# A change to a kernel

A Trainium2 kernel in raw Bass. Each change is traced through the code before it is run; then its result is given, and at the end why.

## The inputs

From the reference program:

~~~python
D_MODEL = 1024
BATCH = 1
SEQ = 256
DEPTH = 1
HEAD_DIM = 64
GRID_W = 64
NA_HEADS = 8
NA_KH = 8
NA_KW = 16
DIL_CONFIGS = ((128, 1), (512, 4), (2048, 16))
DIL_HEADS_PER_GROUP = 4
DIL_HEADS = DIL_HEADS_PER_GROUP * len(DIL_CONFIGS)
DIL_QBLOCK = 64
ROT_DIM = HEAD_DIM // 4
ROPE_THETA = 500000.0
D_FF = -(-8 * D_MODEL // (3 * 256)) * 256
EPS = 1e-6
NEG_INF = -1e30
WA = NA_HEADS * HEAD_DIM
WB = DIL_HEADS * HEAD_DIM
WB_OUT = DIL_HEADS_PER_GROUP * HEAD_DIM
W_IN = 3 * WA + 3 * WB + 2 * D_MODEL
f32 = jnp.float32
DEPTH_2 = 2
D_FF_2 = 2816
CONV_K = 4
SSM_EXPAND = 2
SSM_INNER = SSM_EXPAND * D_MODEL
SSM_HEAD_DIM = 64
SSM_HEADS = SSM_INNER // SSM_HEAD_DIM
SSM_GROUPS = 4
SSM_STATE = 128
SSM_CONV_DIM = SSM_INNER + 2 * SSM_GROUPS * SSM_STATE
SSM_CHUNK = 128
DN_HEADS = 8
DN_HEAD_K = 128
DN_HEAD_V = 128
DN_K_DIM = DN_HEADS * DN_HEAD_K
DN_V_DIM = DN_HEADS * DN_HEAD_V
DN_CONV_DIM = 2 * DN_K_DIM + DN_V_DIM
DN_CHUNK = 64
IN_DIM = sum(IN_SPLIT_SIZES)
def setup_inputs(seed=0):
    out = dict(first_inputs(seed))
    for name, value in second_inputs(seed + 1).items():
        if name != "x":
            out[name + "_2"] = value
    return out
def setup_inputs(seed=0):
    import zlib
    import numpy as np
    out = dict(_drawn_inputs(seed))
    spreads = {}
    factors = {'g_norm1': 8.0,
     'b_gate': 8.0,
     'g_qa': 8.0,
     'g_ka': 8.0,
     'g_qb': 8.0,
     'g_kb': 8.0,
     'rpb': 8.0,
     'ffn1_norm_2': 4.05,
     'ssm_conv_b_2': 3.076,
     'ssm_norm_2': 19.801,
     'dn_norm_2': 30.022,
     'ffn2_norm_2': 5.681,
     'final_norm_2': 8.712,
     'g_norm2': 3.449}
    for name, (base, spread) in spreads.items():
        noise = np.random.default_rng([zlib.crc32(name.encode()), seed]).standard_normal(out[name].shape)
        drawn = base * np.exp(spread * noise) if base else spread * noise
        out[name] = __import__('jax').numpy.asarray(drawn.astype(out[name].dtype))
    for name, factor in factors.items():
        out[name] = (out[name] * factor).astype(out[name].dtype)
    return out
~~~

## The kernel

This version passes the check below. Parts that the changes do not touch are left out, as marked.

~~~python
import concourse.bass as bass
from concourse import mybir
from contextlib import ExitStack
import numpy as np
F32 = mybir.dt.float32
F32R = mybir.dt.float32r
ACT = mybir.ActivationFunctionType
ALU = mybir.AluOpType
AX = mybir.AxisListType
P = 128
S = 256
D = 1024
KT = D // P
# ... lines 14 to 24 left out
UNITS = NA_UNITS + DIL_UNITS
XBC_TILES, QKV_TILES, ZS_TILES, ZD_TILES = 24, 24, 16, 8
CONV_TILES = XBC_TILES + QKV_TILES
B_TILE, C_TILE = 16, 20
GROUPS = 4
SSM_HEADS = 32
DN_HEADS = 8
# ... lines 32 to 39 left out
FFN_PANELS = 3 * HID_PAIRS
Q_WIDE1 = 0
Q_V = Q_WIDE1 + B1_WIDE
# ... lines 43 to 45 left out
Q_LAYERS = Q_FFN0 + FFN_PANELS
L_CONV = CONV_TILES // 2
L_ZS, L_ZD, L_GATES = ZS_TILES // 2, ZD_TILES // 2, KT
L_WIDE = L_CONV + L_ZS + L_ZD + L_GATES
L_PROJ, L_WOUT = 12, 4
LQ_FFN1 = 0
LQ_WIDE = LQ_FFN1 + FFN_PANELS
LQ_PROJ = LQ_WIDE + L_WIDE
LQ_WOUT = LQ_PROJ + L_PROJ
LQ_FFN2 = LQ_WOUT + L_WOUT
L_PANELS = LQ_FFN2 + FFN_PANELS
# ... lines 57 to 60 left out
WIDE0 = B1_WIDE + B1_V
def columns(sizes):
    at, out = 0, {}
# ... lines 64 to 67 left out
PACK1, PACK1_N = columns([("c", 8), ("b_ada", 48), ("g1", 8), ("g2", 8), ("b_gate", 16), ("final", 8),
                          ("g_qa", 1), ("g_ka", 1), ("g_qb", 1), ("g_kb", 1)])
PACK2, PACK2_N = columns([("ffn1", 8), ("mix", 8), ("ffn2", 8), ("conv_w", 4 * CONV_TILES), ("conv_b", CONV_TILES),
# ... lines 71 to 76 stand in the diff
DVE_B1, DVE_LAYER = 256, 512
def build_program(nc, w_stream, ada_stream, x_t, pack1, pack2, consts, ropes, na_bias, out_t):
    with ExitStack() as ctx:
        def sb(name, shape):
            return ctx.enter_context(nc.sbuf_tensor(name, shape, F32))
        def sem(name):
            return ctx.enter_context(nc.semaphore(name))
        ARENA_N = CONV_TILES * S + 10752
        ARENA = sb("ARENA", [P, ARENA_N])
# ... lines 86 to 90 left out
        SQ = sb("SQ", [P, KT * S])
# ... lines 92 to 96 left out
        RMS = sb("RMS", [P, 512])
        RSTD = sb("RSTD", [P, 512])
        PK1 = sb("PK1", [P, PACK1_N])
        PK2 = sb("PK2", [P, PACK2_N])
# ... lines 101 to 107 stand in the diff
        taken = [0]
        def region(n):
            taken[0] += n
            assert taken[0] <= ARENA_N, taken
            return ARENA[:, taken[0] - n:taken[0]]
# ... lines 113 to 125 left out
        NMAX = region(2 * UNITS)
# ... lines 127 to 140 left out
        CONV = region(CONV_TILES * S).rearrange("p (t n) -> p t n", t=CONV_TILES)
        TMP_AT = taken[0]
        QKV = CONV[:, XBC_TILES:, :]
        ZD = CONV[:, B_TILE:B_TILE + ZD_TILES, :]
        GT = QKV[:, DN_HEADS:DN_HEADS + 2 * KT, :]
        CACC = ARENA[:, TMP_AT:TMP_AT + 1024].rearrange("p (b t n) -> p b t n", b=2, t=2)
        SMX = sb("SMX", [P, 8, 2 * SMALL])
# ... lines 148 to 164 left out
        BTOK = region(512)
        SEG = region(2 * 512).rearrange("p (b n) -> p b n", b=2)
# ... lines 167 to 173 stand in the diff
        KBG = region(1024)
        KDEC = region(1024)
# ... lines 176 to 181 left out
        DEC = region(1024)
        DCY = region(1024)
# ... lines 184 to 191 stand in the diff
        hi_ready, lo_ready = sem("hi_ready"), sem("lo_ready")
        panel_used = sem("panel_used")
# ... lines 194 to 199 left out
        branch_hi, branch_lo = sem("branch_hi"), sem("branch_lo")
# ... lines 201 to 207 left out
        wide_free = sem("wide_free")
# ... lines 209 to 232 left out
        y_done, y_taken, yg_ready, ysq_ready, yss_done, yrms_ready, ys_ready = (
            sem("y_done"), sem("y_taken"), sem("yg_ready"), sem("ysq_ready"), sem("yss_done"), sem("yrms_ready"),
# ... lines 235 to 240 stand in the diff
        strict_ready, incl_ready, mt_ready, aqk_ready, qd_ready = (
            sem("strict_ready"), sem("incl_ready"), sem("mt_ready"), sem("aqk_ready"), sem("qd_ready"))
# ... lines 243 to 247 left out
        osq_ready, oss_done, orms_ready, yd_ready = (
            sem("osq_ready"), sem("oss_done"), sem("orms_ready"), sem("yd_ready"))
        def con(name):
            return CON[:, CONSTS[name][0]:CONSTS[name][1]]
# ... lines 252 to 255 left out
        def pk2(name, i=0, n=1):
            return PK2[:, PACK2[name][0] + i:PACK2[name][0] + i + n]
        def tiles(x, t):
            return x.rearrange("p (t n) -> p t n", t=t)
# ... lines 260 to 283 left out
        def _(pool):
# ... lines 285 to 291 left out
            def ada_sum(r, b):
                pool.wait_ge(ada2_loaded[b], 16 * r + 16)
                src, done = tiles(ADA2[:, b, :], KT), 8 * r + 4 * b
# ... lines 295 to 337 left out
        def _(pe):
# ... lines 339 to 341 left out
            def product(out, left, right, start, stop, **kw):
                (lh, ll), (rh, rl) = left, right
                nc.tensor.matmul(out, lh, rh, start=start, stop=False, **kw)
                nc.tensor.matmul(out, lh, rl, start=False, stop=False, **kw)
                return nc.tensor.matmul(out, ll, rh, start=False, stop=stop, **kw)
            def both(parts, f):
                return f(parts[0]), f(parts[1])
            def u_parts(k):
                return UH[:, k, :], UL[:, k, :]
            def norm(n, fill):
                for k in range(KT // 2):
                    pe.wait_ge(squares_ready, KT // 2 * n + k + 1)
                    for e in range(2):
                        mm = nc.tensor.matmul(bank[4][:, 0:S], MEAN_D[:, :], SQ[:, (2 * k + e) * S:(2 * k + e + 1) * S],
                                              start=(k + e == 0), stop=(k == KT // 2 - 1 and e == 1))
                mm.then_inc(sumsq_ready, 1)
# ... lines 358 to 370 stand in the diff
                        src = both(panel(q + e, rr), lambda x: tiles(x, KT))
                        for half in range(2):
                            for k in range(KT):
                                mm = product(bank[4 + 2 * par + half][:, e * S:(e + 1) * S],
                                             both(src, lambda x: x[:, k, half * P:(half + 1) * P]), u_parts(k),
                                             start=(k == 0), stop=(k == KT - 1))
                        mm.then_inc(panel_used, 1)
                def down(i, q, rr, par, first=False, last=False):
                    src = panel(q, rr)
# ... lines 380 to 387 left out
                    mm.then_inc(panel_used, 1)
# ... lines 389 to 411 left out
            for c in range(B1_V):
                src = both(panel(Q_V + c), lambda x: tiles(x, KT))
# ... lines 414 to 520 left out
            with pe.Fori(0, LAYERS) as l:
# ... lines 522 to 558 left out
                    mm = nc.tensor.transpose(bank[7][:, g * P:(g + 1) * P], CONV[:, B_TILE + g, 0:P], con("ident"))
# ... lines 560 to 583 left out
                def scan_out(i):
# ... lines 585 to 588 left out
                    if i % 2 == 0 and m >= 2:
                        pe.wait_ge(y_taken, 8 * l + m - 1)
# ... lines 591 to 599 left out
                decay_rows(0)
                for i in range(16):
                    if i + 1 < 16:
# ... lines 603 to 632 stand in the diff
                                                     con("ident"))
                        mm.then_inc(kv_done, 1)
                    for b in range(2):
                        n = 4 * l + 2 * t + b
                        if 2 * t + b >= 1:
                            pe.wait_ge(mt_ready, n)
                            pe.wait_ge(aqk_ready, n)
# ... lines 640 to 645 left out
                            nc.tensor.matmul(bank[7][:, at], BETA[:, t, h:h + 1].to_broadcast([P, P]), con("ident"),
                                             start=True, stop=True)
# ... lines 648 to 650 left out
                    for v in range(LEVELS):
                        k = (2 * l + t) * LEVELS + v
                        kc = (2 * l + t) * (LEVELS - 1) + v - 1
                        for b in range(2):
# ... lines 655 to 657 left out
                            for e in range(4):
                                at = slice(512 * b + e * P, 512 * b + (e + 1) * P)
# ... lines 660 to 665 stand in the diff
                                at, to = slice(512 * b + e * P, 512 * b + (e + 1) * P), slice(e * P, (e + 1) * P)
                                if v < LEVELS - 1:
# ... lines 668 to 673 stand in the diff
                            at = slice(512 * b + e * P, 512 * b + (e + 1) * P)
                            mm = nc.tensor.matmul(bank[b][:, e * P:(e + 1) * P], KBG[:, at], TT[:, at],
# ... lines 676 to 678 left out
                    for c in range(2):
# ... lines 680 to 683 left out
                        for b in range(2):
                            for e in range(4):
                                h = 4 * b + e
                                to = bank[2 + b][rows, e * P:(e + 1) * P]
# ... lines 688 to 697 left out
                        for h in range(DN_HEADS):
                            to = bank[6][:, h * 64:(h + 1) * 64]
# ... lines 700 to 705 left out
                        for b in range(2 if cg < 3 else 0):
                            for e in range(4):
                                at = slice(512 * b + e * P, 512 * b + (e + 1) * P)
# ... lines 709 to 722 stand in the diff
                    for half in range(2):
                        src = both(panel(Q_LAYERS + LQ_PROJ + 3 * c + half, rounds), lambda x: tiles(x, KT))
                        for e in range(2):
                            for k in range(KT):
                                mm = product(bank[c % 2 * 2][:, e * S:(e + 1) * S],
                                             both(src, lambda x: x[:, k, e * P:(e + 1) * P]),
                                             both((YSH, YSL), lambda x: x[:, half * KT + k, :]),
# ... lines 730 to 735 stand in the diff
                            mm = product(bank[c % 2 * 2 + 1][:, e * S:(e + 1) * S],
                                         both(src, lambda x: x[:, k, e * P:(e + 1) * P]),
                                         (YDH[:, k, :], YDL[:, k, :]), start=(k == 0), stop=(k == KT - 1))
                    mm.then_inc(panel_used, 1)
# ... lines 740 to 744 left out
        def _(act):
            act.dma_start(PK1[:, :], pack1).then_inc(pack1_loaded, 16)
            act.dma_start(H[:, :, :], x_t).then_inc(x_loaded, 16)
            act.sem_inc(wide_free, 2)
            act.sem_inc(conv_ready, 2)
            act.wait_ge(pack1_loaded, 16)
            nc.scalar.activation(CACT[:, :], pk1("c", 0, 8), ACT.Silu).then_inc(c_ready, 1)
            def split(q, rounds=0):
                act.wait_ge(panel_loaded[q % RING], 16 * (q // RING + 1) + 16 * (ROUND // RING) * rounds)
                if q >= PARTS:
                    act.wait_ge(panel_used, q - PARTS + 1 + ROUND * rounds)
                nc.scalar.activation(HI[:, q % PARTS, :], ring[:, q % RING, :], ACT.Copy).then_inc(hi_ready, 1)
            def fill_high(f, counter, before):
                for k in range(KT // 2):
                    act.wait_ge(counter, before(k))
                    nc.scalar.activation(UH[:, 2 * k:2 * k + 2, :], U[:, 2 * k:2 * k + 2, :],
                                         ACT.Copy).then_inc(uh_ready, 1)
# ... lines 762 to 857 left out
            with act.Fori(0, LAYERS) as l:
                used0 = Q_LAYERS + L_PANELS * l
                rounds = L_ROUNDS * l
                fill = FILL_LAYER + 4 * l
                def ahead(q):
                    split(Q_LAYERS + q + PARTS, rounds)
# ... lines 864 to 880 left out
                def conv_in(j, b):
                    act.wait_ge(panel_used, used0 + LQ_WIDE + j + 1)
                    act.wait_ge(conv_step, 192 * l + 8 * j + 8)
                    nc.scalar.activation(XPAD[:, b, :, 3:S + 3], tiles(bank[4 + b][:, :], 2),
                                         ACT.Copy).then_inc(wide_free, 1)
# ... lines 886 to 899 left out
                nc.scalar.activation(BTOK[:, :], bank[7][:, :], ACT.Copy).then_inc(btok_copied, 1)
                for g in range(GROUPS):
                    act.wait_ge(state_done, 4 * l + g + 1)
                    nc.scalar.activation(STATE[:, g * 512:(g + 1) * 512], bank[g][:, :], ACT.Copy).then_inc(state_copied, 1)
                for i in range(16):
# ... lines 905 to 910 left out
                    nc.scalar.activation(SEG[:, i % 2, :], SEG[:, i % 2, :], ACT.Exp).then_inc(decay_ready, 1)
                def group_rms(g):
                    act.wait_ge(yss_done, 4 * l + g + 1)
                    if g >= 2:
                        act.wait_ge(ys_ready, 4 * l + g - 1)
                    nc.scalar.activation(RMS[:, g % 2 * S:g % 2 * S + S], bank[g][:, 0:S], ACT.Sqrt,
                                         bias=EPST[:, :]).then_inc(yrms_ready, 1)
                def group_squares(g):
                    act.wait_ge(yg_ready, 8 * l + 2 * g + 2)
                    if g >= 2:
# ... lines 921 to 956 stand in the diff
                        act.wait_ge(gseg_taken, n + 1)
                        if 2 * t + b >= 1:
# ... lines 959 to 963 left out
                    for v in range(1, LEVELS):
                        k = (2 * l + t) * LEVELS + v
                        for b in range(2):
# ... lines 967 to 972 stand in the diff
                                             scale=-1.0).then_inc(wt_copied, 1)
                    for c in range(2):
                        cg, rows = 2 * t + c, slice(64 * c, 64 * c + 64)
                        for b in range(2):
                            act.wait_ge(vn_done, 8 * l + 2 * cg + b + 1)
                            nc.scalar.activation(VN[rows, 512 * b:512 * b + 512], bank[2 + b][rows, :],
                                                 ACT.Copy).then_inc(vn_copied, 1)
                act.wait_ge(o_copied, 4 * l + 4)
# ... lines 981 to 1001 stand in the diff
                                         ACT.Copy).then_inc(uh_ready, 1)
                for j in range(L_PROJ):
                    ahead(LQ_PROJ + j)
# ... lines 1005 to 1013 left out
        def _(dve):
            base, count = [0], [0]
            def step(ins):
                ins.then_inc(dve_done, 1)
                count[0] += 1
                return count[0]
            def need(number):
                dve.wait_ge(dve_done, base[0] + number)
            def pad(total):
                assert count[0] <= total, count
                need(count[0])
                dve.sem_inc(dve_done, total - count[0])
# ... lines 1026 to 1032 stand in the diff
            dve.sem_inc(conv_step, 16)
            def split(q, rounds=0):
                dve.wait_ge(hi_ready, q + 1 + ROUND * rounds)
# ... lines 1036 to 1042 left out
            def norm(n, fill, gain, shift=None):
                dve.wait_ge(rms_ready, n + 1)
                need(step(nc.vector.reciprocal(RSTD[:, 0:S], RMS[:, 0:S])))
                for k in range(KT):
                    ins = nc.vector.scalar_tensor_tensor(U[:, k, :], H[:, k, :], gain[:, k:k + 1], RSTD[:, 0:S],
# ... lines 1048 to 1083 left out
            def residual(j, src, scale):
# ... lines 1085 to 1088 left out
                for e in range(2):
                    ins = nc.vector.scalar_tensor_tensor(H[:, 2 * j + e, :], src[:, e * S:(e + 1) * S],
# ... lines 1091 to 1095 left out
            for i in range(ADA_FIRST):
                dve.wait_ge(ada1_loaded[i], 16)
                src = tiles(ADA1[:, i, :], KT)
                for k in range(KT):
# ... lines 1100 to 1102 left out
                    else:
                        dve.wait_ge(ada1_step, KT * i + k)
                        ins = nc.vector.scalar_tensor_tensor(out, src[:, k, :], c, out, ALU.mult, ALU.add)
# ... lines 1106 to 1218 left out
            with dve.Fori(0, LAYERS) as l:
# ... lines 1220 to 1224 left out
                def ahead(q):
                    split(Q_LAYERS + q + PARTS, rounds)
# ... lines 1227 to 1261 left out
                with dve.Fori(0, L_CONV // ROUND) as r:
                    for i in range(ROUND):
# ... lines 1264 to 1268 left out
                        for tap in (3, 2, 1, 0):
                            for e2 in range(2):
                                acc, src = CACC[:, b, e2, :], XPAD[:, b, e2, tap:tap + S]
# ... lines 1272 to 1274 left out
                                else:
                                    dve.wait_ge(conv_step, steps + 2 * (3 - tap) + e2 - 1)
                                    ins = nc.vector.scalar_tensor_tensor(acc, src, wt, acc, ALU.mult, ALU.add)
# ... lines 1278 to 1302 left out
                def segment(i):
# ... lines 1304 to 1309 left out
                    nc.vector.tensor_scalar(SEG[:, i % 2, :], SEG[:, i % 2, :], 0.0, None, ALU.min).then_inc(seg_ready, 1)
                def mix(i):
# ... lines 1312 to 1317 left out
                    if t == 1:
                        dve.wait_ge(row_exp_ready, 8 * l + i - 7)
                        nc.vector.tensor_tensor(tiles(CDEC[:, i % 2, :], 4), tiles(CDEC[:, i % 2, :], 4),
                                                each(CONV[:, C_TILE + g, P:2 * P], 4), ALU.mult).then_inc(cdec_ready, 1)
                def scan_out(m):
# ... lines 1323 to 1325 left out
                    for e2 in range(4):
                        x_ = CONV[:, 4 * g + e2, tok]
                        ins = nc.vector.scalar_tensor_tensor(x_, x_, pk2("ssm_d", 4 * g + e2),
                                                             bank[2 + m % 2][:, e2 * P:(e2 + 1) * P], ALU.mult, ALU.add)
                    ins.then_inc(y_taken, 1)
                segment(0)
                for i in range(16):
                    if i + 1 < 16:
                        segment(i + 1)
                    mix(i)
# ... lines 1336 to 1350 stand in the diff
                    for e2 in range(4):
                        x_ = CONV[:, 4 * g + e2, :]
# ... lines 1353 to 1364 stand in the diff
                        b = m_ % 2
                        at, hs = slice(512 * b, 512 * b + 512), slice(4 * b, 4 * b + 4)
                        dve.wait_ge(kv_done, 8 * l + 4 * t + m_ + 1)
                        src = tiles(bank[m_][:, :], 4)
# ... lines 1369 to 1375 left out
                    def gseg(b):
# ... lines 1377 to 1381 left out
                        nc.vector.tensor_scalar(DCY[:, at], DCY[:, at], 0.0, None, ALU.min).then_inc(gseg_ready, 1)
# ... lines 1383 to 1385 left out
                    def weights(b):
                        n, at = 4 * l + 2 * t + b, slice(512 * b, 512 * b + 512)
                        dve.wait_ge(incl_ready, n + 1)
                        nc.vector.tensor_tensor(AQK[:, at], bank[5][:, :], DCY[:, at], ALU.mult).then_inc(aqk_ready, 1)
# ... lines 1390 to 1395 left out
                    for v in range(LEVELS):
                        k = (2 * l + t) * LEVELS + v
                        kc = (2 * l + t) * (LEVELS - 1) + v - 1
                        for b in range(2):
                            at = slice(512 * b, 512 * b + 512)
                            if v == 0:
                                dve.wait_ge(inv_u_done, 2 * k + b + 1)
                                nc.vector.tensor_tensor(tiles(TI[:, at], 4), each(con("ident"), 4),
                                                        tiles(bank[b][:, :], 4), ALU.subtract)
                                nc.vector.tensor_tensor(tiles(TT[:, at], 4), each(con("ident"), 4),
                                                        tiles(CS[:, at], 4), ALU.subtract).then_inc(inv_ready, 1)
                                continue
                            dve.wait_ge(inv_ready, 2 * k + b - 1)
                            dve.wait_ge(inv_v_done, 2 * kc + b + 1)
                            if v < LEVELS - 1:
# ... lines 1411 to 1416 stand in the diff
                        nc.vector.tensor_copy(QKV[:, 0:DN_HEADS, r0:r0 + 64],
                                              tiles(bank[6][:, :], 8)).then_inc(o_copied, 1)
                        for b in range(2 if cg < 3 else 0):
                            at = slice(512 * b, 512 * b + 512)
# ... lines 1421 to 1425 left out
                                nc.vector.tensor_tensor(ST[:, at], ST[:, at], bank[b][:, :],
                                                        ALU.add).then_inc(st_ready, 1)
# ... lines 1428 to 1449 stand in the diff
                for c in range(4):
                    dve.wait_ge(panel_used, used0 + LQ_PROJ + 3 * (c + 1))
                    merge(c, 4 + 4 * l, bank[c % 2 * 2], bank[c % 2 * 2 + 1], GT[:, 0:8, :], GT[:, 8:16, :],
# ... lines 1453 to 1456 left out
                for j in range(4):
                    ahead(LQ_WOUT + j)
                    dve.wait_ge(panel_used, used0 + LQ_WOUT + j + 1)
# ... lines 1460 to 1463 left out
                dve.wait_ge(panel_used, used0 + L_PANELS)
# ... lines 1465 to 1511 left out
    for at in (0, HD):
# ... lines 1513 to 1536 left out
    at = np.where(seen, row_off * (2 * NA_KW - 1) + col_off, flat.shape[1] - 1)
# ... lines 1538 to 1591 left out
~~~

## The check

Each version is built for the chip and then run in the instruction-level simulator with its race detector on. The run must end, and the outputs must be finite and agree with the reference within bounds. A version can fail by a data race, a semaphore race, a deadlock, NaN or inf, wrong values, a read of memory that it has not written, or a refusal by the build. The simulator fills memory that was never written with NaN and refuses most reads of bytes that still belong to an earlier tile. The race detector takes semaphore waits and drains, with what follows from them, as order. Queue order serves between TensorE's matmuls and transposes, except in the row-tile case below; on another engine it does not order a compute instruction's write after an earlier compute instruction's read, whatever the distance. It also counts as data races, when nothing orders them, two engines on one PSUM bank and 32-partition quadrant, reads included; two matmuls from different row tiles of one tiling mode into one bank and quadrant; and two Pool instructions in which different Q7 cores both read or both write the same 16 partitions, the cores being counted from each operand's start partition. A wait on an engine's compute instruction covers its earlier compute instructions. Most reads of SBUF or PSUM bytes last written under another tensor's name are refused, padding included.

## Change 1, to the kernel above

~~~diff
--- before.py
+++ after.py
@@ -71,6 +71,12 @@
                           ("ssm_norm", 16), ("ssm_d", 16), ("dn_norm", 1), ("small_b", SMALL), ("a_log", SP_COLS),
                           ("small_w", KT * SMALL)])
 LEVELS = 6
+LATE_GATES = 3
+assert L_ZD == LEVELS - 2 and L_GATES - LATE_GATES == LEVELS - 1
+def late_panel(t, level):
+    if level == 0 or (t == 0 and level > L_ZD):
+        return None
+    return level - 1 if t == 0 else L_ZD + level - 1
 CONSTS, CONSTS_N = columns([("ident", P), ("cum128", P), ("cum64", P), ("strict64", P), ("same64", P),
                             ("half0", P), ("half1", P), ("levels", LEVELS * P)])
 ROPES, ROPES_N = columns([("head64", P), ("swap", P), ("cos", S), ("sin", S), ("dil", DIL_GROUPS * 2 * S)])
@@ -101,7 +107,6 @@
         CON = sb("CON", [P, CONSTS_N])
         MEAN_D = sb("MEAN_D", [P, P])
         MEAN_G = sb("MEAN_G", [P, P])
-        MEAN_V = sb("MEAN_V", [P, P])
         ONES = sb("ONES", [P, P])
         EPST = sb("EPST", [P, 1])
         XPAD = sb("XPAD", [P, 2, 2, S + 3])
@@ -167,7 +172,9 @@
         MIX = region(2 * 512).rearrange("p (b n) -> p b n", b=2)
         CDEC = region(2 * 512).rearrange("p (b n) -> p b n", b=2)
         XEND = SQ
-        ZT = SEG
+        ZT = ARENA[:, TMP_AT:TMP_AT + 1024].rearrange("p (b n) -> p b n", b=2)
+        QSQ = ARENA[:, TMP_AT + 1024:TMP_AT + 5120].rearrange("p (b t n) -> p b t n", b=8, t=2)
+        QROOT, QR = sb("QROOT", [P, 2, 16]), sb("QR", [P, 2, 16])
         YSL, YDL = part_over("YSL", 0, [P, 16, S]), part_over("YDL", XBC_TILES * S, [P, 8, S])
         YSH, YDH = part_over("YSH", TMP_AT, [P, 16, S]), part_over("YDH", TMP_AT + 16 * S, [P, 8, S])
         taken[0] = TMP_AT
@@ -184,8 +191,6 @@
         ST = SQ[:, 0:1024]
         CS = SQ[:, 1024:2048]
         WT = UB
-        def ROOT(pr):
-            return (DEC, DCY)[pr % 4 // 2][:, pr % 2 * 512:pr % 2 * 512 + 512]
         VN = MT
         bank = [ctx.enter_context(nc.psum_tensor(f"bank{i}", [P, 512], F32)) for i in range(8)]
         panel_loaded = [sem(f"panel_loaded{i}") for i in range(RING)]
@@ -235,6 +240,7 @@
             sem("ys_ready"))
         qksq_ready, qkss_done, qkrms_ready, qk_ready = (
             sem("qksq_ready"), sem("qkss_done"), sem("qkrms_ready"), sem("qk_ready"))
+        qkr_ready, qkb_done, or_ready, ob_done = sem("qkr_ready"), sem("qkb_done"), sem("or_ready"), sem("ob_done")
         kv_done, kv_taken, kk_done, gseg_taken, gseg_ready, grow_ready, gdec_ready = (
             sem("kv_done"), sem("kv_taken"), sem("kk_done"), sem("gseg_taken"), sem("gseg_ready"),
             sem("grow_ready"), sem("gdec_ready"))
@@ -358,13 +364,23 @@
                 if fill is not None:
                     pe.wait_ge(ul_ready, 4 * fill + 4)
             def wide(w, q, rounds, par):
+                for e in range(2):
+                    wide_half(w, q, rounds, par, e)
+            def wide_half(w, q, rounds, par, e):
                 src = both(panel(q, rounds), lambda x: tiles(x, KT))
-                pe.wait_ge(wide_free, w + 1)
-                for e in range(2):
-                    for k in range(KT):
-                        mm = product(bank[4 + par][:, e * S:(e + 1) * S], both(src, lambda x: x[:, k, e * P:(e + 1) * P]),
-                                     u_parts(k), start=(k == 0), stop=(k == KT - 1))
-                mm.then_inc(panel_used, 1)
+                if e == 0:
+                    pe.wait_ge(wide_free, w + 1)
+                for k in range(KT):
+                    mm = product(bank[4 + par][:, e * S:(e + 1) * S], both(src, lambda x: x[:, k, e * P:(e + 1) * P]),
+                                 u_parts(k), start=(k == 0), stop=(k == KT - 1))
+                if e == 1:
+                    mm.then_inc(panel_used, 1)
+            def squares_summed(sq, tile, out):
+                for t in range(2):
+                    mm = nc.tensor.matmul(out(t, tile), sq[:, t * P:(t + 1) * P], ONES[:, 0:1], start=True, stop=True)
+                return mm
+            def spread_tokens(out, column):
+                return nc.tensor.matmul(out, column.to_broadcast([P, P]), con("ident"), start=True, stop=True)
             def ffn(f, q0, rounds):
                 def gate_up(q, rr, par):
                     for e in range(2):
@@ -603,30 +619,50 @@
                         decay_rows(i + 1)
                     scan_out(i)
                 pe.wait_ge(y_taken, 8 * l + 8)
-                for j in range(L_ZS + L_ZD):
-                    wide(w0 + L_CONV + j, Q_LAYERS + LQ_WIDE + L_CONV + j, rounds, j % 2)
-                    if j % 2 == 0 or j < 3 or (j - 3) // 2 >= GROUPS:
-                        continue
-                    g = (j - 3) // 2
+                qss = lambda t, i: bank[6 + i // 8][:, 8 * t + i % 8:8 * t + i % 8 + 1]
+                def group_sum(g):
                     pe.wait_ge(ysq_ready, 4 * l + g + 1)
+                    if g >= 2:
+                        pe.wait_ge(yrms_ready, 4 * l + g - 1)
                     for e in range(4):
                         at = g % 2 * 1024 + e * S
-                        mm = nc.tensor.matmul(bank[g][:, 0:S], MEAN_G[:, :], SQ[:, at:at + S], start=(e == 0),
+                        mm = nc.tensor.matmul(bank[g % 2][:, 0:S], MEAN_G[:, :], SQ[:, at:at + S], start=(e == 0),
                                               stop=(e == 3))
                     mm.then_inc(yss_done, 1)
+                def qk_spread(pr):
+                    pe.wait_ge(qkr_ready, 2 * l + pr // 4 + 1)
+                    if pr >= 2:
+                        pe.wait_ge(qk_ready, 8 * l + pr - 1)
+                    for e in range(2):
+                        for t in range(2):
+                            mm = spread_tokens(bank[2 + pr % 2][:, e * S + t * P:e * S + (t + 1) * P],
+                                               QR[:, t, 2 * pr + e:2 * pr + e + 1])
+                    mm.then_inc(qkb_done, 1)
+                for j in range(L_ZS):
+                    wide(w0 + L_CONV + j, Q_LAYERS + LQ_WIDE + L_CONV + j, rounds, j % 2)
+                    if 1 <= j <= 4:
+                        for pr in (2 * j - 2, 2 * j - 1):
+                            pe.wait_ge(qksq_ready, 8 * l + pr + 1)
+                            for e in range(2):
+                                mm = squares_summed(QSQ[:, pr, e, :], 2 * pr + e, qss)
+                        if j % 2 == 0:
+                            mm.then_inc(qkss_done, 1)
+                    if j % 2 == 1 and j >= 3:
+                        group_sum((j - 3) // 2)
+                    if 4 <= j:
+                        qk_spread(2 * j - 8)
+                        qk_spread(2 * j - 7)
+                group_sum(3)
                 pe.wait_ge(yrms_ready, 4 * l + 4)
-                for pr in range(8):
-                    pe.wait_ge(qksq_ready, 8 * l + pr + 1)
-                    if pr >= 4:
-                        pe.wait_ge(qkrms_ready, 8 * l + pr - 3)
-                    nc.tensor.matmul(bank[pr % 4][:, :], ONES[:, :], SQ[:, pr % 4 * 512:pr % 4 * 512 + 512],
-                                     start=True, stop=True).then_inc(qkss_done, 1)
                 pe.wait_ge(qk_ready, 8 * l + 8)
+                def late_wide(j, e):
+                    wide_half(w0 + L_CONV + L_ZS + j, Q_LAYERS + LQ_WIDE + L_CONV + L_ZS + j, rounds, j % 2, e)
                 for t in range(2):
                     tok = slice(t * P, (t + 1) * P)
                     if t == 1:
                         pe.wait_ge(st_ready, 6 * l + 4)
                         pe.wait_ge(o_copied, 4 * l + 2)
+                        pe.wait_ge(wide_free, 2 + w0 + L_CONV + L_ZS + L_ZD)
                     for m in range(4):
                         for e in range(4):
                             mm = nc.tensor.transpose(bank[m][:, e * P:(e + 1) * P], QKV[:, 8 + 4 * m + e, tok],
@@ -660,6 +696,11 @@
                                 mm = nc.tensor.matmul(bank[b][:, e * P:(e + 1) * P], CS[:, at],
                                                       TI[:, at] if v else con("ident"), start=True, stop=True)
                             mm.then_inc(inv_u_done, 1)
+                        late = late_panel(t, v)
+                        if late is not None:
+                            if v == 1:
+                                pe.wait_ge(aqk_ready, 4 * l + 2 * t + 2)
+                            late_wide(late, 0)
                         for b in range(2 if v else 0):
                             pe.wait_ge(inv_u_copied, 2 * kc + b + 1)
                             for e in range(4):
@@ -668,6 +709,8 @@
                                     nc.tensor.matmul(bank[2 + b][:, to], TT[:, at], UB[:, at], start=True, stop=True)
                                 mm = nc.tensor.matmul(bank[6 + b][:, to], UB[:, at], TT[:, at], start=True, stop=True)
                             mm.then_inc(inv_v_done, 1)
+                        if late is not None:
+                            late_wide(late, 1)
                     for b in range(2):
                         pe.wait_ge(inv_ready, 2 * ((2 * l + t) * LEVELS + LEVELS - 1) + b + 1)
                         for e in range(4):
@@ -709,14 +752,25 @@
                                 mm = nc.tensor.matmul(bank[b][:, e * P:(e + 1) * P], KDEC[rows, at], VN[rows, at],
                                                       start=True, stop=True)
                             mm.then_inc(st_done, 1)
-                for pr in range(4):
-                    pe.wait_ge(osq_ready, 4 * l + pr + 1)
-                    nc.tensor.matmul(bank[pr][:, :], MEAN_V[:, :], SQ[:, pr * 512:pr * 512 + 512], start=True,
-                                     stop=True).then_inc(oss_done, 1)
-                for j in range(L_GATES):
-                    jj = L_CONV + L_ZS + L_ZD + j
-                    wide(w0 + jj, Q_LAYERS + LQ_WIDE + jj, rounds, j % 2)
-                pe.wait_ge(branch_lo, 12 * l + 12)
+                oss = lambda t, i: bank[6][:, 8 * t + i:8 * t + i + 1]
+                for j in range(LATE_GATES):
+                    for e in range(2):
+                        late_wide(L_ZD + L_GATES - LATE_GATES + j, e)
+                    if j == 0:
+                        for h in range(DN_HEADS):
+                            pe.wait_ge(osq_ready, 4 * l + h // 2 + 1)
+                            mm = squares_summed(SQ[:, h * S:(h + 1) * S], h, oss)
+                        mm.then_inc(oss_done, 1)
+                    if j == 1:
+                        pe.wait_ge(or_ready, l + 1)
+                        for h in range(DN_HEADS):
+                            for t in range(2):
+                                mm = spread_tokens(bank[h // 2][:, h % 2 * S + t * P:h % 2 * S + (t + 1) * P],
+                                                   QR[:, t, h:h + 1])
+                            if h % 2:
+                                mm.then_inc(ob_done, 1)
+                pe.wait_ge(yd_ready, 4 * l + 4)
+                pe.wait_ge(branch_lo, 12 * l + 8)
                 for c in range(4):
                     if c >= 2:
                         pe.wait_ge(merged_ready, 4 + 4 * l + c - 1)
@@ -730,6 +784,8 @@
                                              start=(half + e + k == 0), stop=(half == 1 and k == KT - 1),
                                              skip_group_check=True)
                         mm.then_inc(panel_used, 1)
+                    if c == 0:
+                        pe.wait_ge(branch_lo, 12 * l + 12)
                     src = both(panel(Q_LAYERS + LQ_PROJ + 3 * c + 2, rounds), lambda x: tiles(x, KT))
                     for e in range(2):
                         for k in range(KT):
@@ -921,36 +977,38 @@
                         act.wait_ge(yss_done, 4 * l + g - 1)
                     nc.scalar.activation(tiles(SQ[:, g % 2 * 1024:g % 2 * 1024 + 1024], 4),
                                          CONV[:, 4 * g:4 * g + 4, :], ACT.Square).then_inc(ysq_ready, 1)
-                for j in range(L_ZS + L_ZD):
+                def qk_root(i):
+                    act.wait_ge(qkss_done, 2 * l + i + 1)
+                    nc.scalar.activation(QROOT[:, :, 8 * i:8 * i + 8], tiles(bank[6 + i][:, 0:16], 2),
+                                         ACT.Sqrt, bias=EPST[:, :]).then_inc(qkrms_ready, 1)
+                act.wait_ge(y_taken, 8 * l + 8)
+                for j in range(L_ZS):
                     ahead(LQ_WIDE + L_CONV + j)
                     act.wait_ge(panel_used, used0 + LQ_WIDE + L_CONV + j + 1)
-                    src = tiles(bank[4 + j % 2][:, :], 2)
-                    if j < L_ZS:
-                        if j == 0:
-                            act.wait_ge(y_taken, 8 * l + 8)
-                        if j >= 2:
-                            act.wait_ge(yg_ready, 8 * l + j - 1)
-                        nc.scalar.activation(tiles(ZT[:, j % 2, :], 2), src, ACT.Silu).then_inc(wide_free, 1)
-                    else:
-                        z0 = 2 * (j - L_ZS)
-                        nc.scalar.activation(ZD[:, z0:z0 + 2, :], src, ACT.Silu).then_inc(wide_free, 1)
-                    if j % 2 == 0 and 2 <= j <= 2 * GROUPS:
+                    if j >= 2:
+                        act.wait_ge(yg_ready, 8 * l + j - 1)
+                    nc.scalar.activation(tiles(ZT[:, j % 2, :], 2), tiles(bank[4 + j % 2][:, :], 2),
+                                         ACT.Silu).then_inc(wide_free, 1)
+                    if j < 4:
+                        for pr in (2 * j, 2 * j + 1):
+                            nc.scalar.activation(QSQ[:, pr, :, :], QKV[:, 2 * pr:2 * pr + 2, :],
+                                                 ACT.Square).then_inc(qksq_ready, 1)
+                    if j % 2 == 0 and j >= 2:
                         group_squares(j // 2 - 1)
-                    if j % 2 == 0 and 4 <= j < 4 + 2 * GROUPS:
-                        group_rms(j // 2 - 2)
-                def qk_rms(pr):
-                    act.wait_ge(qkss_done, 8 * l + pr + 1)
-                    if pr >= 4:
-                        act.wait_ge(qk_ready, 8 * l + pr - 3)
-                    nc.scalar.activation(ROOT(pr), bank[pr % 4][:, :], ACT.Sqrt, bias=EPST[:, :]).then_inc(qkrms_ready, 1)
-                for pr in range(8):
-                    if pr >= 4:
-                        act.wait_ge(qkss_done, 8 * l + pr - 3)
-                    nc.scalar.activation(tiles(SQ[:, pr % 4 * 512:pr % 4 * 512 + 512], 2),
-                                         QKV[:, 2 * pr:2 * pr + 2, :], ACT.Square).then_inc(qksq_ready, 1)
-                    if pr >= 1:
-                        qk_rms(pr - 1)
-                qk_rms(7)
+                    if j in (3, 5):
+                        qk_root((j - 3) // 2)
+                    if j in (5, 7):
+                        group_rms((j - 5) // 2)
+                group_squares(3)
+                group_rms(2)
+                group_rms(3)
+                def late_gate(j):
+                    q = LQ_WIDE + L_CONV + L_ZS + j
+                    ahead(q)
+                    act.wait_ge(panel_used, used0 + q + 1)
+                    to, func = (ZD[:, 2 * j:2 * j + 2, :], ACT.Silu) if j < L_ZD else \
+                        (GT[:, 2 * (j - L_ZD):2 * (j - L_ZD) + 2, :], ACT.Sigmoid)
+                    nc.scalar.activation(to, tiles(bank[4 + j % 2][:, :], 2), func).then_inc(wide_free, 1)
                 for t in range(2):
                     for b in range(2):
                         n = 4 * l + 2 * t + b
@@ -967,6 +1025,11 @@
                             act.wait_ge(inv_u_done, 2 * k + b + 1)
                             nc.scalar.activation(UB[:, 512 * b:512 * b + 512], bank[b][:, :],
                                                  ACT.Copy).then_inc(inv_u_copied, 1)
+                        late = late_panel(t, v - 1)
+                        if late is not None:
+                            late_gate(late)
+                    if late_panel(t, LEVELS - 1) is not None:
+                        late_gate(late_panel(t, LEVELS - 1))
                     for b in range(2):
                         act.wait_ge(wt_done, 4 * l + 2 * t + b + 1)
                         nc.scalar.activation(WT[:, 512 * b:512 * b + 512], bank[b][:, :], ACT.Copy,
@@ -981,21 +1044,20 @@
                 for pr in range(4):
                     nc.scalar.activation(tiles(SQ[:, pr * 512:pr * 512 + 512], 2), QKV[:, 2 * pr:2 * pr + 2, :],
                                          ACT.Square).then_inc(osq_ready, 1)
-                for pr in range(4):
-                    act.wait_ge(oss_done, 4 * l + pr + 1)
-                    nc.scalar.activation(ROOT(pr), bank[pr][:, :], ACT.Sqrt, bias=EPST[:, :]).then_inc(orms_ready, 1)
-                for j in range(L_GATES):
-                    q = LQ_WIDE + L_CONV + L_ZS + L_ZD + j
-                    ahead(q)
-                    act.wait_ge(panel_used, used0 + q + 1)
-                    nc.scalar.activation(GT[:, 2 * j:2 * j + 2, :], tiles(bank[4 + j % 2][:, :], 2),
-                                         ACT.Sigmoid).then_inc(wide_free, 1)
+                for j in range(8):
                     nc.scalar.activation(YSH[:, 2 * j:2 * j + 2, :], CONV[:, 2 * j:2 * j + 2, :],
                                          ACT.Copy).then_inc(branch_hi, 1)
-                    if j >= 4:
-                        act.wait_ge(yd_ready, 4 * l + j - 3)
-                        nc.scalar.activation(YDH[:, 2 * j - 8:2 * j - 6, :], QKV[:, 2 * j - 8:2 * j - 6, :],
-                                             ACT.Copy).then_inc(branch_hi, 1)
+                    if j == 3:
+                        late_gate(L_ZD + L_GATES - LATE_GATES)
+                        act.wait_ge(oss_done, l + 1)
+                        nc.scalar.activation(QROOT[:, :, 0:8], tiles(bank[6][:, 0:16], 2), ACT.Sqrt, bias=EPST[:, :],
+                                             scale=1.0 / P).then_inc(orms_ready, 1)
+                for j in range(1, LATE_GATES):
+                    late_gate(L_ZD + L_GATES - LATE_GATES + j)
+                for j in range(4):
+                    act.wait_ge(yd_ready, 4 * l + j + 1)
+                    nc.scalar.activation(YDH[:, 2 * j:2 * j + 2, :], QKV[:, 2 * j:2 * j + 2, :],
+                                         ACT.Copy).then_inc(branch_hi, 1)
                 def merged_high(c):
                     act.wait_ge(merged_ready, 4 + 4 * l + c + 1)
                     nc.scalar.activation(UH[:, 2 * c:2 * c + 2, :], U[:, 2 * c:2 * c + 2, :],
@@ -1026,7 +1088,6 @@
                 count[0] = 0
             nc.vector.memset(MEAN_D[:, :], 1.0 / D)
             nc.vector.memset(MEAN_G[:, :], 1.0 / 512)
-            nc.vector.memset(MEAN_V[:, :], 1.0 / P)
             nc.vector.memset(ONES[:, :], 1.0)
             nc.vector.memset(XPAD[:, :, :, :], 0.0)
             nc.vector.memset(EPST[:, :], EPS).then_inc(fills_done, 1)
@@ -1336,15 +1397,7 @@
                     if i % 2 == 0 and i >= 2:
                         scan_out(i // 2 - 1)
                 scan_out(7)
-                for j in range(L_ZS + L_ZD):
-                    ahead(LQ_WIDE + L_CONV + j)
-                    if j < L_ZS:
-                        dve.wait_ge(wide_free, 2 + WIDE0 + L_WIDE * l + L_CONV + j + 1)
-                        x_ = CONV[:, 2 * j:2 * j + 2, :]
-                        nc.vector.tensor_tensor(x_, x_, tiles(ZT[:, j % 2, :], 2), ALU.mult).then_inc(yg_ready, 1)
-                    if j % 2 == 1 or not 4 <= j < 4 + 2 * GROUPS:
-                        continue
-                    g = j // 2 - 2
+                def group_norm(g):
                     dve.wait_ge(yrms_ready, 4 * l + g + 1)
                     rs = slice(g % 2 * S, g % 2 * S + S)
                     need(step(nc.vector.reciprocal(RSTD[:, rs], RMS[:, rs])))
@@ -1353,12 +1406,37 @@
                         ins = nc.vector.scalar_tensor_tensor(x_, x_, pk2("ssm_norm", 4 * g + e2), RSTD[:, rs],
                                                              ALU.mult, ALU.mult)
                     ins.then_inc(ys_ready, 1)
-                for pr in range(8):
-                    dve.wait_ge(qkrms_ready, 8 * l + pr + 1)
-                    need(step(nc.vector.reciprocal(ROOT(pr), ROOT(pr))))
+                def qk_reciprocal(i):
+                    dve.wait_ge(qkrms_ready, 2 * l + i + 1)
+                    cols = slice(8 * i, 8 * i + 8)
+                    r_ = nc.vector.reciprocal(QR[:, :, cols], QROOT[:, :, cols])
+                    if i == 1:
+                        r_.then_inc(qkr_ready, 1)
+                        return
+                    need(step(r_))
+                    nc.vector.tensor_scalar(QR[:, :, cols], QR[:, :, cols], P ** -0.5, None, ALU.mult).then_inc(qkr_ready, 1)
+                def qk_norm(pr):
+                    dve.wait_ge(qkb_done, 8 * l + pr + 1)
                     x_ = QKV[:, 2 * pr:2 * pr + 2, :]
-                    nc.vector.scalar_tensor_tensor(x_, x_, P ** -0.5 if pr < 4 else 1.0, tiles(ROOT(pr), 2), ALU.mult,
-                                                   ALU.mult).then_inc(qk_ready, 1)
+                    nc.vector.tensor_tensor(x_, x_, tiles(bank[2 + pr % 2][:, :], 2), ALU.mult).then_inc(qk_ready, 1)
+                for j in range(L_ZS):
+                    ahead(LQ_WIDE + L_CONV + j)
+                    dve.wait_ge(wide_free, 2 + WIDE0 + L_WIDE * l + L_CONV + j + 1)
+                    x_ = CONV[:, 2 * j:2 * j + 2, :]
+                    nc.vector.tensor_tensor(x_, x_, tiles(ZT[:, j % 2, :], 2), ALU.mult).then_inc(yg_ready, 1)
+                    if j in (3, 5):
+                        qk_reciprocal((j - 3) // 2)
+                    if j in (5, 7):
+                        group_norm((j - 5) // 2)
+                    if j >= 5:
+                        qk_norm(2 * j - 10)
+                        qk_norm(2 * j - 9)
+                qk_norm(6)
+                qk_norm(7)
+                group_norm(2)
+                group_norm(3)
+                def late_low(j):
+                    ahead(LQ_WIDE + L_CONV + L_ZS + j)
                 for t in range(2):
                     tok = slice(t * P, (t + 1) * P)
                     for m_ in range(4):
@@ -1411,6 +1489,11 @@
                                 nc.vector.tensor_tensor(TI[:, at], TI[:, at], bank[2 + b][:, :], ALU.subtract)
                             nc.vector.tensor_tensor(TT[:, at], TT[:, at], bank[6 + b][:, :],
                                                     ALU.subtract).then_inc(inv_ready, 1)
+                        late = late_panel(t, v - 1) if v else None
+                        if late is not None:
+                            late_low(late)
+                    if late_panel(t, LEVELS - 1) is not None:
+                        late_low(late_panel(t, LEVELS - 1))
                     for c in range(2):
                         cg, r0 = 2 * t + c, t * P + 64 * c
                         dve.wait_ge(o_done, 4 * l + cg + 1)
@@ -1428,22 +1511,26 @@
                             else:
                                 nc.vector.tensor_copy(ST[:, at], bank[b][:, :]).then_inc(st_ready, 1)
                 def branch_low(i, low, high, x_):
-                    dve.wait_ge(branch_hi, 12 * l + i)
+                    dve.wait_ge(branch_hi, 12 * l + i + 1)
                     nc.vector.tensor_tensor(low, x_, high.bitcast(F32), ALU.subtract).then_inc(branch_lo, 1)
-                for j in range(L_GATES):
-                    ahead(LQ_WIDE + L_CONV + L_ZS + L_ZD + j)
-                    if j < 4:
-                        dve.wait_ge(orms_ready, 4 * l + j + 1)
-                        need(step(nc.vector.reciprocal(ROOT(j), ROOT(j))))
-                        x_ = QKV[:, 2 * j:2 * j + 2, :]
-                        need(step(nc.vector.scalar_tensor_tensor(x_, x_, pk2("dn_norm"), tiles(ROOT(j), 2), ALU.mult,
-                                                                 ALU.mult)))
-                        nc.vector.tensor_tensor(x_, x_, ZD[:, 2 * j:2 * j + 2, :], ALU.mult).then_inc(yd_ready, 1)
+                for j in range(8):
                     at = slice(2 * j, 2 * j + 2)
-                    branch_low(j + 1 + max(0, j - 4), YSL[:, at, :], YSH[:, at, :], CONV[:, at, :])
-                    if j >= 4:
-                        at = slice(2 * j - 8, 2 * j - 6)
-                        branch_low(j + 1 + j - 3, YDL[:, at, :], YDH[:, at, :], QKV[:, at, :])
+                    branch_low(j, YSL[:, at, :], YSH[:, at, :], CONV[:, at, :])
+                    if j == 3:
+                        late_low(L_ZD + L_GATES - LATE_GATES)
+                dve.wait_ge(orms_ready, l + 1)
+                nc.vector.reciprocal(QR[:, :, 0:8], QROOT[:, :, 0:8]).then_inc(or_ready, 1)
+                for j in range(1, LATE_GATES):
+                    late_low(L_ZD + L_GATES - LATE_GATES + j)
+                for j in range(4):
+                    dve.wait_ge(ob_done, 4 * l + j + 1)
+                    x_ = QKV[:, 2 * j:2 * j + 2, :]
+                    need(step(nc.vector.scalar_tensor_tensor(x_, x_, pk2("dn_norm"), tiles(bank[j][:, :], 2), ALU.mult,
+                                                             ALU.mult)))
+                    nc.vector.tensor_tensor(x_, x_, ZD[:, 2 * j:2 * j + 2, :], ALU.mult).then_inc(yd_ready, 1)
+                for j in range(4):
+                    at = slice(2 * j, 2 * j + 2)
+                    branch_low(8 + j, YDL[:, at, :], YDH[:, at, :], QKV[:, at, :])
                 dve.wait_ge(wide_free, 2 + WIDE0 + L_WIDE * l + L_WIDE)
                 for j in range(3):
                     ahead(LQ_PROJ + j)
~~~

### Trace

1. Hunks in order.
- `LATE_GATES = 3` and `late_panel`: t=0, v=1..4 give panels 0..3; t=1, v=1..5 give 4..8.
- `MEAN_V` and `ROOT` are removed. `ZT` moves to `TMP_AT`+0..1024, `QSQ` is new at +1024..5120, `QROOT` and `QR` are new, and four semaphores are added.
- PE: `wide_half`, `squares_summed` (into bank 6/7) and `spread_tokens` are new. `group_sum` writes `bank[g % 2]` in place of `bank[g]`. `qk_spread` writes banks 2/3. Late panels go into banks 4/5 inside the level loop. The tail is reordered and the `branch_lo` wait is split.
- ACT: `qk_root`, the `QSQ` squares, a new schedule for `group_rms`, `late_gate`, and reordered `YSH`/`YDH` copies.
- DVE: `group_norm`, `qk_reciprocal`, `qk_norm`, `late_low` and a new tail.

2. Constants. L_ZS=8, L_ZD=4, L_GATES=8, LEVELS=6, so 4==4 and 8-3==5 and the assert holds. `QSQ` holds 8·2·256=4096 columns, ending at 5120, inside the 10752 after `TMP_AT`. `QROOT` and `QR` add 256 B and `MEAN_V` frees 512 B, so SBUF use shrinks. The semaphore total cannot be formed from the printed lines.

3. Do producer and consumer of the group sums still agree on the bank? The writer is now `matmul(bank[g % 2][:, 0:S], MEAN_G...)`. The reader `group_rms` is unchanged at lines 912 to 917: `activation(RMS[...], bank[g][:, 0:S], ACT.Sqrt, bias=EPST)`.
- g=0: written to bank 0, read from bank 0. g=1: bank 1 on both sides.
- g=2: written to bank 0 at PE j=7, read from bank 2.
- g=3: written to bank 1 after the loop, read from bank 3.

No hunk touches the `group_rms` body, so groups 2 and 3 read the wrong bank on every schedule.

4. What do banks 2 and 3 hold at those reads? `qk_spread(pr)` writes `bank[2 + pr % 2]`, all 512 columns. PE order at j=7 is wide(7), `group_sum(2)`, `qk_spread(6)` (bank 2), `qk_spread(7)` (bank 3), then `group_sum(3)`. These banks hold the broadcast of `QR`, reciprocals of square roots with an `EPST` bias, so positive and finite. Sqrt of them is finite and nonzero. The values alone would give wrong, finite outputs for SSM groups 2 and 3.

5. Is the read of bank 2 in `group_rms(2)` ordered against the other users of bank 2? Its waits are `yss_done >= 4l+3` and `ys_ready >= 4l+1`.
- `yss_done` reaches 3 on the last matmul of `group_sum(2)`, which PE issues before `qk_spread(6)`. It does not cover the later write.
- `ys_ready` reaches 1 at DVE `group_norm(0)`, in trip j=5.
- Earlier on the ACT queue, `group_squares(3)` waits `yg_ready >= 8l+8` and `yss_done >= 4l+2`. The eighth `yg_ready` comes from the DVE multiply at j=7, which follows `wide_free` from the Silu of wide(7), and so `panel_used` of wide(7). On PE that is also before `qk_spread(6)`.
- ACT `ahead` at j=7 waits on `panel_used` of an earlier panel.
- In the other direction, `qk_spread(6)` waits `qkr_ready >= 2l+2` and `qk_ready >= 8l+5`, both DVE events. `qk_ready` 5 is `qk_norm(4)` at j=7, which follows `group_norm(1)` and so `yrms_ready >= 4l+2`, that is `group_rms(1)`. `group_rms(2)` is not covered.

The ACT read of `bank[2][:, 0:S]` and the PE write of `qk_spread(6)` into the same bytes have no order between them. DVE `qk_norm(4)` and `qk_norm(6)` also read bank 2 with no link to that ACT read. The Trainium skill, "PSUM — Partial Sum Buffer", states that two engines on one bank and quadrant collide, reads against reads included. This is a data race on every schedule, in layer 0.

6. `group_rms(3)` on bank 3. It waits `yss_done >= 4`, from `group_sum(3)`, which follows `qk_spread(7)` on PE, so the write is covered. It also waits `ys_ready >= 2` (`group_norm(1)`). DVE `qk_norm(7)` reads bank 3 after the loop. Nothing ACT waits on comes from DVE after `qk_norm(7)`, and `qk_norm(7)` waits only `qkb_done`. This is a second unordered pair, ACT read against DVE read.

7. Can a deadlock stop the run before step 5? Running the loop:
- PE j=1 waits `qksq_ready` 1, 2, given at ACT j=0. PE j=4 waits 7, 8, given at ACT j=3.
- `qkss_done` is incremented at PE j=2 and j=4. ACT `qk_root(0)` at j=3 waits 1 and `qk_root(1)` at j=5 waits 2. Pairs 0..3 give i=0..7 in bank 6, pairs 4..7 give i=8..15 in bank 7, so the root read of bank 6 is apart from the writes to bank 7.
- PE j=3 `group_sum(0)` needs `ysq_ready` 1, given at ACT j=2.
- PE j=4 spreads 0 and 1 need `qkr_ready` 1 from DVE j=3, which needs ACT j=3, which needs wide(3). Met.
- PE j=5 `qk_spread(2)` needs `qk_ready` 1 from DVE j=5, which first passes `qk_reciprocal(1)` and `group_norm(0)`. Both rest on ACT j=5, which needs wide(5), `qkss_done` 2 and `yss_done` 1, all earlier on PE.
- PE j=7 `group_sum(2)` needs `ysq_ready` 3 (ACT j=6) and `yrms_ready` 1 (ACT j=5).

No cycle stands before `group_rms(2)`. The DVE `split` body is partly left out.

8. New aliases before that point. `ZT` and `QSQ` overlay `ARENA` regions at `TMP_AT` under the same tensor name. ACT writes them after `act.wait_ge(y_taken, 8 * l + 8)`, which is the last DVE `scan_out` and rests on the PE scan matmuls; those waits are left out. `ZT` slot reuse is closed by `act.wait_ge(yg_ready, 8 * l + j - 1)`. `QR[:, :, 0:8]` is written by the reciprocal, fenced by `need(step(r_))`, and scaled before `qkr_ready`. `qk_norm` takes one PSUM input, which is legal. `to_broadcast` as lhsT has the form of the `BETA` matmul, an SBUF column against `ident`, with a 128-column output inside one bank.

9. Later places. Late panels write bank 5, which DVE `weights` reads. `pe.wait_ge(aqk_ready, 4 * l + 2 * t + 2)` at v=1 closes that. Reuse at t=1 waits `wide_free` for all four ZD panels. `branch_hi` counts 8+4=12 and `branch_lo` is waited at 8 and 12, matching the order YSL then YDL. `GT` overlays the K and V tiles, and the late gates write them during t=1. The lines that read those tiles in t=1 are partly left out. All of this comes after step 5.

10. Weighing. The bank mismatch of step 3 is certain. Its first effect is the read in `group_rms(2)`, unordered against the PE write of `qk_spread(6)` and the DVE reads of bank 2. The conflict on bank 3 follows. The wrong norms of groups 2 and 3 show only at the final comparison, and no NaN arises from positive inputs. The forecast is a PSUM data race on bank 2.

Verdict before the run: it fails with a data race (chance of passing: 2 in 100).

### Result

The version failed with a data race.

~~~text
PsumBankConflict: PSUM bank conflict (core 0): DVE READ(bank2) and the earlier Activation READ(bank2) both use PSUM bank 2, partitions 0-31, and nothing orders them: the earlier instruction is Activation instruction #420 and engine DVE is only synchronized with Activation instructions through #418.
Prior Instruction I-9090 : ACT Activation wait:S[ys_ready]>=R[Activation_tmp_8849] out=[dt.float32@RMS_set:[[512, 128], [1, 256]]] in=[dt.float32@bank2_set:[[512, 128], [1, 256]], dt.float32@EPST_set:[[1, 128], [1, 1]], 1, 0] func=ActivationFunctionType.Sqrt  update:S[yrms_ready]++1
Current Instruction I-11656 : DVE TensorTensor wait:S[qkb_done]>=R[DVE_tmp_11327] out=[dt.float32@ARENA_set+8192:[[23040, 128], [1, 512]]] in=[dt.float32@ARENA_set+8192:[[23040, 128], [1, 512]], dt.float32@bank2_set:[[512, 128], [1, 512]]] op=AluOpType.mult  update:S[qk_ready]++1
~~~

## Trying a fix

Steps 3 and 5 found it: Activation #420, the Sqrt of `group_rms(2)`, reads `bank2`, while DVE, synchronized only through #418, reads `bank2` in `qk_norm`. The reader needs `bank[g % 2]`, where `group_sum` now writes; this also mends `group_rms(3)` on bank 3.

~~~diff
--- before.py
+++ after.py
@@ -970,5 +970,5 @@
                     if g >= 2:
                         act.wait_ge(ys_ready, 4 * l + g - 1)
-                    nc.scalar.activation(RMS[:, g % 2 * S:g % 2 * S + S], bank[g][:, 0:S], ACT.Sqrt,
+                    nc.scalar.activation(RMS[:, g % 2 * S:g % 2 * S + S], bank[g % 2][:, 0:S], ACT.Sqrt,
                                          bias=EPST[:, :]).then_inc(yrms_ready, 1)
                 def group_squares(g):
~~~

Groups 2 and 3 are now read where they were summed. `yss_done` orders each read after its write, the `yrms_ready` wait with g - 1 orders bank reuse, and the wait for 4 protects banks 0 and 1 afterwards. Banks 2 and 3 stay with the query and key norms. No count or space changes. The remaining risk is a hidden fault in the late panels or the reordered tail, whose neighbours are partly left out. Chance of passing: 77 in 100.

The patched version passed the check.

The run confirms that the patched version passes with the late panels and the reordered tail in place, though it was not run on a chip. The one-line patch cures the fault: it adds no wait and gives up no part of the change. The bank 3 read of `group_rms(3)` moved with the same line, so no other place is left to mend. No run tested the change's hunks one by one.

## Why change 1 failed

The rule is in the message and the Trainium skill, "PSUM — Partial Sum Buffer", which agree: two engines on one bank and quadrant must be ordered, reads included.

In the original kernel the sum lay in `bank[g]`, and `pe.wait_ge(yrms_ready, 4 * l + 4)` held back the bank's reuse.

A chip would be harmed (not run): groups 2 and 3 take their root from the broadcast `QR` on any schedule, and overlapping reads raise `PSUM_COLLISION`.

The trace in hindsight. Step 3 found the bank mismatch and step 5 decided it, naming `qk_norm(4)` among the unordered reads. Step 5 led with `qk_spread(6)`, but that write waits for `qk_ready` 5, raised by `qk_norm(4)`, so the DVE read precedes it.

One statement in step 5 is inexact: `ahead` waits on "an earlier panel". In layer 0 it waits for `Q_LAYERS + LQ_WIDE + L_CONV + 8`, the count of wide(7) itself; the conclusion stands.

The bank 3 conflict of step 6, which no run reported, leaves with the same repair, since `group_rms(3)` then reads bank 1. Steps 2, 7, 8 and 9 left points open on omitted lines; the pass of the patched version settles them for the simulator only.

To carry over. When a change remaps a producer's PSUM bank index, compare it with the index at every reader, including readers outside the diff, for each loop value. Then check which engines now use the vacated banks and what orders them.
